# A change to a kernel

A Trainium2 kernel in raw Bass. Each change is traced through the code before it is run; then its result is given, and at the end why.

## The inputs

From the reference program:

~~~python
D_MODEL = 2048
BATCH = 1
SEQ = 256
DEPTH = 2
N_A_LAYERS = DEPTH // 2
N_B_LAYERS = DEPTH - N_A_LAYERS
RWKV_HEAD = 64
RWKV_HEADS = D_MODEL // RWKV_HEAD
D_DECAY_LORA = max(32, int(round(1.8 * D_MODEL ** 0.5 / 32)) * 32)
D_AAA_LORA = max(32, int(round(1.8 * D_MODEL ** 0.5 / 32)) * 32)
D_GATE_LORA = max(32, int(round(0.6 * D_MODEL ** 0.8 / 32)) * 32)
GN_EPS = 64e-5
MOBA_HEAD_DIM = 128
MOBA_HEADS = D_MODEL // MOBA_HEAD_DIM
MOBA_BLOCK = 256
MOBA_TOPK = 3
MOBA_Q_CHUNK = 32
NEG = -1e30
D_FF = ((8 * D_MODEL // 3 + 255) // 256) * 256
ALPHA = (2 * DEPTH) ** 0.25
BETA = (8 * DEPTH) ** -0.25
LN_EPS = 1e-5
kernel_name = "yoco_rwkv7_moba_deepnorm"
_drawn_inputs = setup_inputs
def setup_inputs(seed: int = 0) -> dict:
    key = jax.random.key(seed)
    ks = iter(jax.random.split(key, 40))
    f32 = jnp.float32
    D, F, H, N = D_MODEL, D_FF, RWKV_HEADS, RWKV_HEAD
    A, Bn = N_A_LAYERS, N_B_LAYERS
    HD = MOBA_HEADS * MOBA_HEAD_DIM
    def dense(shape, fan_in, scale=1.0):
        return jax.random.normal(next(ks), shape, f32) * (scale * fan_in ** -0.5)
    def noise(shape, s):
        return jax.random.normal(next(ks), shape, f32) * s
    ratio = jnp.arange(D, dtype=f32) / (D - 1)
    w0_base = -6.0 + 5.0 * ratio ** 0.85 + 0.5
    return {
        "x": jax.random.normal(next(ks), (BATCH, SEQ, D), f32),
        "a_mix": jax.random.uniform(next(ks), (A, 6, D), f32, 0.1, 0.9),
        "a_w_r": dense((A, D, D), D),
        "a_w_k": dense((A, D, D), D),
        "a_w_v": dense((A, D, D), D),
        "a_w_o": dense((A, D, D), D, BETA),
        "a_w0": w0_base[None, :] + noise((A, D), 0.1),
        "a_w1": dense((A, D, D_DECAY_LORA), D, 0.1),
        "a_w2": dense((A, D_DECAY_LORA, D), D_DECAY_LORA, 0.1),
        "a_a0": noise((A, D), 0.1),
        "a_a1": dense((A, D, D_AAA_LORA), D, 0.1),
        "a_a2": dense((A, D_AAA_LORA, D), D_AAA_LORA, 0.1),
        "a_g1": dense((A, D, D_GATE_LORA), D),
        "a_g2": dense((A, D_GATE_LORA, D), D_GATE_LORA),
        "a_k_k": 0.85 + noise((A, D), 0.02),
        "a_k_a": 1.0 + noise((A, D), 0.02),
        "a_r_k": -0.04 + noise((A, H, N), 0.02),
        "a_lnx_w": 1.0 + noise((A, D), 0.02),
        "a_lnx_b": noise((A, D), 0.02),
        "kv_w_k": dense((D, HD), D),
        "kv_w_v": dense((D, HD), D),
        "b_w_q": dense((Bn, D, HD), D),
        "b_w_o": dense((Bn, HD, D), HD, BETA),
        "ffn_w_gate": dense((DEPTH, D, F), D),
        "ffn_w_up": dense((DEPTH, D, F), D),
        "ffn_w_down": dense((DEPTH, F, D), F, BETA),
        "ln1_w": 1.0 + noise((DEPTH, D), 0.02),
        "ln1_b": noise((DEPTH, D), 0.02),
        "ln2_w": 1.0 + noise((DEPTH, D), 0.02),
        "ln2_b": noise((DEPTH, D), 0.02),
    }
def setup_inputs(seed=0):
    import zlib
    import numpy as np
    out = dict(_drawn_inputs(seed))
    spreads = {}
    factors = {'a_w1': 8.0,
     'a_w2': 8.0,
     'a_a0': 5.771,
     'a_a1': 8.0,
     'a_a2': 8.0,
     'a_k_k': 8.0,
     'a_k_a': 8.0,
     'a_r_k': 7.811,
     'a_lnx_w': 8.0,
     'a_lnx_b': 8.0}
    for name, (base, spread) in spreads.items():
        noise = np.random.default_rng([zlib.crc32(name.encode()), seed]).standard_normal(out[name].shape)
        drawn = base * np.exp(spread * noise) if base else spread * noise
        out[name] = __import__('jax').numpy.asarray(drawn.astype(out[name].dtype))
    for name, factor in factors.items():
        out[name] = (out[name] * factor).astype(out[name].dtype)
    return out
~~~

## The kernel

This version passes the check below. Parts that the changes do not touch are left out, as marked.

~~~python
from contextlib import ExitStack
import numpy as np
import concourse.bass as bass
from concourse import mybir
F32 = mybir.dt.float32
F32R = mybir.dt.float32r
ALU = mybir.AluOpType
ACT = mybir.ActivationFunctionType
AX = mybir.AxisListType
P = 128
D = 2048
T = 256
TT = T // P
KT = D // P
NB = 512
# ... lines 16 to 20 left out
RING = 4
# ... lines 22 to 26 left out
CJ = KT // KC
# ... lines 28 to 32 left out
PAIRS = D // P
GROUPS = PAIRS // 2
# ... lines 35 to 52 left out
STEPS = 8
# ... lines 54 to 95 left out
PH = {}
_c = _j = 0
for _name, _jobs, _per in (("proj", 10, CJ), ("wo", NJ, CJ), ("up0", 2 * FB, CJ), ("down0", NJ, CF), ("kvq", 12, CJ),
                           ("ao", NJ, CJ), ("up1", 2 * FB, CJ), ("down1", NJ, CF)):
    assert _c % RING == 0 and _j % 2 == 0
    PH[_name] = (_c, _j)
# ... lines 102 to 104 left out
LANDED = {PH[n][0] + RING + e: e for n in ("up0", "kvq", "up1") for e in range(PLAIN)}
class Count:
    def __init__(self, sem):
        self.sem, self.base, self.n = sem, 0, 0
    def up(self, ins):
        ins.then_inc(self.sem, 1)
# ... lines 111 to 120 left out
def trunk(nc, x, rows, rwkv_rows, lora, w, consts, ln_rows, y):
    with ExitStack() as ctx:
        def sem(name):
            return ctx.enter_context(nc.semaphore(name))
        def sb(name, shape, dt=F32, stack=ctx):
            return stack.enter_context(nc.sbuf_tensor(name, shape, dt))
# ... lines 127 to 134 left out
        bsum = sb("bsum", [P, TT, 2 * PAIRS])
# ... lines 136 to 146 left out
        ident = sb("ident", [P, P])
# ... lines 148 to 150 left out
        with ExitStack() as early:
            big = sb("big", [P, 124 * 256], stack=early)
        with ExitStack() as early:
            held = sb("held", [P, 36 * 256], F32R, stack=early)
        common = sb("common", [P, 36 * 256])
        hThi = sb("hThi", [P, FT, T], F32R)
        hTlo = sb("hTlo", [P, FT, T], F32R)
        ps = ctx.enter_context(nc.psum_tensor("ps", [P, 8, NB], F32))
        def carve(base, at, *shape):
            n = int(np.prod(shape))
            v = base[:, at:at + n]
            if len(shape) == 1:
                return v
            names = "abcd"[:len(shape)]
            return v.rearrange(f"p ({' '.join(names)}) -> p {' '.join(names)}", **{q: n for q, n in zip(names[:-1], shape[:-1])})
        KB = 256
        K_ = carve(big, 0, TT, D)
        L_ = carve(big, 16 * KB, TT, D)
        hw = carve(big, 32 * KB, T)
        ha = carve(big, 33 * KB, T)
        hg = carve(big, 34 * KB, 2, T)
        mtmp = carve(big, 36 * KB, 2, KC, T)
        R_ = carve(big, 40 * KB, TT, D)
        KN_ = carve(big, 56 * KB, TT, D)
        A_ = carve(big, 72 * KB, TT, D)
        xT = carve(big, 88 * KB, KT, T + 1)
        V_ = carve(big, 88 * KB, TT, D)
        xxT = carve(big, 104 * KB + KB // 2, KT, T)
        LK = big[:, 16 * KB:96 * KB].rearrange("p (n x) -> p n x", n=2)
        rowsn = carve(big, 121 * KB, P)
        rowsl = carve(big, 122 * KB, P)
        xn = K_
        w1 = carve(big, 56 * KB, KT, LR)
        a1 = carve(big, 62 * KB, KT, LR)
        g1 = carve(big, 40 * KB, KT, LG)
        mix_w, mix_g = carve(big, 16 * KB, RING2, T), carve(big, 24 * KB, RING2, T)
        mix_a = carve(big, 72 * KB, KT, T)
        warm = carve(big, 36 * KB, T)
        w2 = carve(big, 0, D)
        a2 = carve(big, 8 * KB, D)
# ... lines 191 to 197 left out
        masks = carve(big, 121 * KB, C_CAP - C_TI)
        def mask(at, *shape):
            return carve(masks, at - C_TI, *shape)
        tri_i, ind, eye64 = mask(C_TI, P), mask(C_IND, 2), mask(C_I64, CHUNK)
        mask_lv, mask_ar = mask(C_LM, LEVELS, CHUNK), mask(C_AR, 2 * CHUNK)
        G = [tmp(place, 8 * 4 * CHUNK).rearrange("p (l x t n h c) -> p l x t n h c", l=2, x=2, t=TT, n=2, h=2) for place in ("rec2", "a2t")]
        RI = [tmp(place, 2, 4, 3, CHUNK) for place in ("rec2", "a2t")]
        XT = [tmp(place, 2, 4 * CHUNK) for place in ("rec2", "a2t")]
        X, Z, XS = tmp("rec2", 2, 4 * CHUNK), tmp("rec2", 2, 4 * CHUNK), tmp("rec2", 4 * CHUNK)
        BK = tmp("rec2", 2, 2, TT, P)
        UHW = tmp("a2t", 2, 4, 2, CHUNK)
        MQ = tmp("a2t", 2, 3, P)
        S = tmp("a2t", 2, 3, CHUNK)
        PC = carve(pad_ring, 0, 3, 2, 4)
        y_sq = carve(big, 32 * KB, TT, 2 * P)
        parb, parw = carve(a2t, 28 * KB, 2, 2 * P), carve(a2t, 30 * KB, 2, 2 * P)
        g2p = [tmp("rec2", 2, 2 * P) for _ in range(3)]
        E = carve(big, 36 * KB, 2, TT, 2 * P)
        BH = (A_, K_)
        rk = carve(big, 32 * KB, NB)
        ntmp = carve(big, 36 * KB, TT, NB)
        zf = carve(big, 104 * KB + KB // 2, WHOLE * KC, T)
        rawf = raw[:].rearrange("p s k n -> p s (k n)").rearrange("p s (k n) -> p s k n", k=FK)
        H = carve(common, 0, TT, D)
        Zn = carve(common, 16 * KB, TT, D)
        hF = carve(a2t, KT * T, KT, T)
        gtmp = carve(common, 32 * KB, TT, NB)
        hB = carve(common, 16 * KB, 16, TT, 32)
        hR = carve(common, 20 * KB, 4, 4, TT, 32)
        wb = carve(big, 40 * KB, 2, D)
        wb_last = carve(a2t, 0, 2, D)
        land = carve(big, 88 * KB, PLAIN, KC, NB)
        spare = alo.rearrange("p (s k m) t -> p s k (m t)", s=RING, k=KC)
        done = carve(held, 0, TT, D)
        done_k = [done[:, t, 0:KC * NB].rearrange("p (k n) -> p k n", k=KC) for t in range(TT)]
        held_hi = [spare[:, 0], spare[:, 2], done_k[0], carve(held, 32 * KB, KC, NB)]
        held_lo = [spare[:, 1], spare[:, 3], done_k[1], done[:, :, KC * NB:KC * NB + NB]]
# ... lines 235 to 240 stand in the diff
        PT = [carve(big, (114 + 3 * n) * KB, 2, 3 * P) for n in range(2)]
        cap = carve(big, 120 * KB, 3 * P)
        raw_landed = [sem(f"raw_landed{s}") for s in range(RING)]
        hi_done, split_done, chunk_used = sem("hi_done"), sem("split_done"), sem("chunk_used")
        bank_free = [sem("bank_free0"), sem("bank_free1")]
        x_in = [sem(f"x_in{b}") for b in range(NX)]
        warm_set = sem("warm_set")
        rows_in, lnrows_in, wa2_in, id_in = (sem(n) for n in ("rows_in", "lnrows_in", "wa2_in", "id_in"))
        lora1_in = [sem(f"lora1_in{q}") for q in range(NP)]
        lora1_step = sem("lora1_step")
        xt_made, xt_copied, xx_done, rows_made = (
            sem(n) for n in ("xt_made", "xt_copied", "xx_done", "rows_made"))
        lmix_done, lora1_made, lora1_copied, ones_set, lora2_made, lora2_copied = (
            sem(n) for n in ("lmix_done", "lora1_made", "lora1_copied", "ones_set", "lora2_made", "lora2_copied"))
        mix_done, mixhi_done, act_ready = sem("mix_done"), sem("mixhi_done"), sem("act_ready")
        dve_step = sem("dve_step")
        masks_in, h0_in, wb_in, cap_in = (sem(n) for n in ("masks_in", "h0_in", "wb_in", "cap_in"))
        cum_made, cum_read, decay_done, nat_done = (sem(n) for n in ("cum_made", "cum_read", "decay_done", "nat_done"))
        pc_made, pc_set = sem("pc_made"), sem("pc_set")
        ix_set, iz_made, iz_set, ixt_made, ixt_set, first_set, moved = (
            sem(n) for n in ("ix_set", "iz_made", "iz_set", "ixt_made", "ixt_set", "first_set", "moved"))
        y_centred, y_squared = sem("y_centred"), sem("y_squared")
        names = ("tr_made arT_set bkT_set g_made g_set av_made av_set uhw_made uhw_set "
                 "post_made s_made s_set y_made y_set")
        lq = [{n: sem(f"lane{s}_{n}") for n in names.split()} for s in range(2)]
        zz_done, idle_set, y_normed, pool_step = (sem(n) for n in ("zz_done", "idle_set", "y_normed", "pool_step"))
        parb_in, parw_in = ([sem(f"{n}{s}") for s in range(2)] for n in ("parb_in", "parw_in"))
        g2_in = [sem(f"g2_in{s}") for s in range(3)]
        bonus_set, last_z = sem("bonus_set"), sem("last_z")
        npar_in, rk_in, sq_asked, sq_done = (sem(n) for n in ("npar_in", "rk_in", "sq_asked", "sq_done"))
        fill_landed = [sem(f"fill_landed{s}") for s in range(RING)]
        fill_used, fill_copied = sem("fill_used"), sem("fill_copied")
        ix_turned, xt_kept = sem("ix_turned"), sem("xt_kept")
        nk_done = sem("nk_done")
        gate_made, gate_kept = sem("gate_made"), sem("gate_kept")
        z_tr, z_tr_done = sem("z_tr"), sem("z_tr_done")
        zt_kept, zhi_done, w_used = sem("zt_kept"), sem("zhi_done"), sem("w_used")
        tile_done = sem("tile_done")
        var_set, root_set, half_set = (sem(n) for n in ("var_set", "root_set", "half_set"))
        xhat_done, ln_tr, ln_aff, ln_hi, h_done = (sem(n) for n in ("xhat_done", "ln_tr", "ln_aff", "ln_hi", "h_done"))
        h_blocked, h_landed, hhi_done, hlo_done = (sem(n) for n in ("h_blocked", "h_landed", "hhi_done", "hlo_done"))
# ... lines 282 to 287 stand in the diff
            def chunk(c, s, src):
                if not isinstance(c, int) or c >= RING:
                    sp.wait_ge(split_done, c - (RING - 1))
                sp.dma_start(raw[:, s], src.rearrange("(k p) n -> p k n", p=P)).then_inc(raw_landed[s], 16)
            def stream(c0, mats, kt, col):
                for n, m in enumerate(mats):
                    for j in range(kt // KC):
                        c = n * (kt // KC) + j
                        chunk(c0 + c, c % RING, m[j * KC * P:(j + 1) * KC * P, col])
            def stream_first(c0, m, done):
                for ch in range(CJ):
                    rows = m[ch * KC * P:(ch + 1) * KC * P, 0:NB]
                    if c0 + ch in LANDED:
                        s = ch % RING
                        sp.wait_ge(raw_landed[s], (c0 // RING + 1) * 16)
                        sp.wait_ge(chunk_used, done)
                        sp.dma_start(land[:, ch - RING], rows.rearrange("(k p) n -> p k n", p=P)).then_inc(raw_landed[s], 16)
                    else:
                        chunk(c0 + ch, ch % RING, rows)
            def stream_next(c0, m, cs):
                for ch in range(CJ):
                    rows = m[ch * KC * P:(ch + 1) * KC * P, cs]
                    if ch < PLAIN:
                        sp.wait_ge(chunk_used, c0 - CJ + ch + 1)
                        sp.wait_ge(raw_landed[ch], ((c0 + ch) // RING) * 16)
                        sp.dma_start(raw[:, ch], rows.rearrange("(k p) n -> p k n", p=P)).then_inc(raw_landed[ch], 16)
                    else:
                        chunk(c0 + ch, ch % RING, rows)
            def blocks(c0, mats, kt, n, n0=0):
                per = len(mats) * kt // KC
                if per % RING:
                    with sp.Fori(0, n // 2) as i:
                        for b in range(2):
                            for j in range(kt // KC):
                                c = b * (kt // KC) + j
# ... lines 323 to 326 left out
                else:
                    with sp.Fori(0, n) as i:
                        stream(i * per + c0, mats, kt, bass.ds(i * NB + n0 * NB, NB))
# ... lines 330 to 371 left out
            stream_first(PH["kvq"][0], w["kv_k"], PH["kvq"][0] - RING)
            stream_next(PH["kvq"][0] + CJ, w["kv_k"], slice(NB, 2 * NB))
            blocks(PH["kvq"][0] + 2 * CJ, [w["kv_k"]], KT, NJ - 2, 2)
            for n, m in enumerate(("kv_v", "q")):
                blocks(PH["kvq"][0] + (n + 1) * NJ * CJ, [w[m]], KT, NJ)
# ... lines 377 to 391 left out
        def _(pool):
# ... lines 393 to 473 left out
                    load_b(g)
            for g in range(2, 4):
                finish(g)
                load_w(g + 2)
            bonus(GROUPS - 2)
            for g in range(4, GROUPS - 2):
                finish(g)
                load_w(g + 2)
            bonus(GROUPS - 1)
            finish(GROUPS - 2)
            pool.wait_ge(lq[0]["post_made"], GROUPS)
            wait_aside(6, lq[1]["post_made"], GROUPS)
            pool.wait_ge(chunk_used, PH["wo"][0] + RING)
            nc.gpsimd.dma_start(H, xv).then_inc(h0_in, 16)
            lnw = lambda n: ln_rows[n // 2, n % 2].partition_broadcast(P)
            def load_wb(n, ready, value):
                pool.wait_ge(ready, value)
                nc.gpsimd.dma_start(wb, lnw(n)).then_inc(wb_in, 16)
            def root(n, t):
                pool.wait_ge(var_set, n * TT + t + 1)
                nc.gpsimd.tensor_tensor(rstd[:, t:t + 1], var[:, t:t + 1], small[:, 0:1], ALU.pow).then_inc(root_set, 1)
            load_wb(0, z_tr, KT // KC)
            nc.gpsimd.memset(small[:, 0:1], -0.5).then_inc(half_set, 1)
            pool.wait_ge(half_set, 1)
            def turn_hidden(i):
                pool.wait_ge(h_blocked, i + 1)
                for a in range(4):
                    for q in range(4):
                        nc.gpsimd.dma_start(hR[32 * q:32 * (q + 1), a], hB[32 * a:32 * (a + 1), 4 * q:4 * (q + 1)]).then_inc(h_landed, 16)
            for t in range(TT):
                root(0, t)
            for i in range(FB):
                turn_hidden(i)
            root(1, 0)
# ... lines 508 to 513 stand in the diff
            for i in range(FB, 2 * FB):
                turn_hidden(i)
            pool.wait_ge(chunk_used, PH["down1"][0])
            nc.gpsimd.dma_start(wb_last, lnw(3)).then_inc(wb_in, 16)
            for t in range(TT):
                root(3, t)
        def half(n):
            return slice(n * CHUNK, (n + 1) * CHUNK)
        @block.tensor
        def _(pe):
            mm, tr = nc.tensor.matmul, nc.tensor.transpose
            def chunk(c, ch, parity, kt, hi, lo):
                s = (ch + (CF * parity if kt == FT else 0)) % RING
                pe.wait_ge(split_done, c + (ch + 1))
                for k2 in range(KC):
                    k = ch * KC + k2
                    for t in range(TT):
                        o, tok = ps[:, 2 * parity + t, :], slice(t * P, (t + 1) * P)
                        mm(o, hi[:, k, tok], whi[:, s, k2, :], start=(k == 0), stop=False)
                        mm(o, hi[:, k, tok], wlo[:, s, k2, :], start=False, stop=False)
                        last = mm(o, lo[:, k, tok], whi[:, s, k2, :], start=False, stop=(k == kt - 1))
                last.then_inc(chunk_used, 1)
            def job(c, u, parity, kt, hi, lo):
                pe.wait_ge(bank_free[parity], u + 1)
                for ch in range(kt // KC):
                    chunk(c, ch, parity, kt, hi, lo)
            def last_job(c, u, kt, hi, lo):
                per = kt // KC
                kept = 2 * RING if c + per == CHUNKS else RING
                pe.wait_ge(bank_free[1], u + 1)
                for ch in range(per - kept):
                    chunk(c, ch, 1, kt, hi, lo)
                for t in range(TT):
                    tok = slice(t * P, (t + 1) * P)
                    for ch in range(per - kept, per):
                        s = (ch + (CF if kt == FT else 0)) % RING
# ... lines 550 to 552 left out
                        for k2 in range(KC):
                            k = ch * KC + k2
                            mm(ps[:, 2 + t, :], hi[:, k, tok], wh[:, k2, :], start=False, stop=False)
                            mm(ps[:, 2 + t, :], hi[:, k, tok], wl[:, k2, :], start=False, stop=False)
                            last = mm(ps[:, 2 + t, :], lo[:, k, tok], wh[:, k2, :], start=False, stop=(k == kt - 1))
# ... lines 558 to 561 left out
            def last_two(c, j, kt, hi, lo):
                job(c, j // 2, 0, kt, hi, lo)
                last_job(c + kt // KC, j // 2, kt, hi, lo)
            def first_job(c, u, ready, ready0):
                pe.wait_ge(bank_free[0], u + 1)
# ... lines 567 to 569 left out
            def jobs(c0, j0, n, kt, hi, lo):
                per = kt // KC
                with pe.Fori(0, n // 2) as i:
                    for b in range(2):
                        job(i * (2 * per) + (c0 + b * per), i + j0 // 2, b, kt, hi, lo)
            def x_turned(g):
# ... lines 576 to 578 left out
                for k2 in range(KC):
                    for t in range(TT):
                        k = g * KC + k2
                        last = tr(ps[:, g % 3, k2 * T + t * P:k2 * T + (t + 1) * P], xn[:, t, k * P:(k + 1) * P], ident[:])
                last.then_inc(xt_made, 1)
            def lora_step(k):
# ... lines 585 to 588 left out
                w = mm(ps[0:LR, 4, 0:T], w1[:, k, :], mix_w[:, k % RING2, :], start=(k == 0), stop=last)
                pe.wait_ge(lmix_done, 3 * k + 2)
                a = mm(ps[0:LR, 5, 0:T], a1[:, k, :], mix_a[:, k, :], start=(k == 0), stop=last)
# ... lines 592 to 595 left out
                for m in range(2):
                    g = mm(ps[:, 6 + m, 0:T], g1[:, k, m * P:(m + 1) * P], mix_g[:, k % RING2, :], start=(k == 0), stop=last)
                g.then_inc(lora1_made if last else lora1_step, 1)
            def warm_up(n):
                for _ in range(n):
                    mm(ps[:, 7, 0:T], warm[:, 0:P], warm, start=True, stop=True)
# ... lines 602 to 606 left out
            tr(ps[:, 3, 0:6 * KT], rowsn[0:6 * KT], ident[0:6 * KT, 0:6 * KT]).then_inc(rows_made, 1)
# ... lines 608 to 610 left out
            for k in range(KT):
# ... lines 612 to 614 left out
                if k == 1:
                    pe.wait_ge(lnrows_in, 16)
                    pe.wait_ge(bank_free[0], 1)
                    tr(ps[:, 3, 0:P], rowsl, ident[:]).then_inc(rows_made, 1)
            pe.wait_ge(xt_copied, KT // KC)
            for b in range(2):
                pe.wait_ge(bank_free[b], 1)
            pe.wait_ge(wa2_in, 64)
            pe.wait_ge(ones_set, 2)
            for n in range(2 * NJ):
# ... lines 625 to 629 left out
                for t in range(TT):
                    last = mm(ps[:, LORA_BANKS[n % 3] + t, :], h[0:LR + 1, t * P:(t + 1) * P],
# ... lines 632 to 638 left out
            def decays(g):
# ... lines 640 to 642 left out
                mm(ps[:, 4], tri_i, L_[:, :, cs], start=True, stop=True).then_inc(cum_made, 1)
            def transposes_of(g):
# ... lines 645 to 647 left out
                for a in range(2):
                    for t in range(TT):
                        j = 2 * a + t
                        last = tr(ps[:, 2, j * P:(j + 1) * P], E[:, 0, t, a * P:(a + 1) * P], ident[:])
                last.then_inc(pc_made, 1)
                for a, q in enumerate(lq):
# ... lines 654 to 658 left out
                    for t in range(TT):
                        tr(arT[:, 0, t], KN_[:, t, pairs], ident[:])
                        tr(arT[:, 1, t], R_[:, t, pairs], ident[:])
                    for n in range(2):
                        for t in range(TT):
                            last = tr(bkT[:, n, t], BH[n][:, t, pairs], ident[:])
                    last.then_inc(q["tr_made"], 1)
            def products(g, a):
# ... lines 667 to 669 left out
                for x in range(2):
                    for t in range(TT):
                        for u in range(2):
                            for h in range(2):
                                last = mm(ps[half(u), 4 + 2 * a + h, (x * TT + t) * P:(x * TT + t + 1) * P], BK[half(h), a, x, t, half(u)],
# ... lines 675 to 683 left out
            def values(g):
# ... lines 685 to 688 left out
                crossed(lambda j, h, t, a, u, v: mm(B_of(a)[v, half(j)], G[g % 2][u, a, 1, t, 0, h], V_[u, t, columns(g, a, h)],
# ... lines 690 to 696 left out
            def inner(g, l):
# ... lines 698 to 700 left out
                quarters(lambda j, h, t, a, u, v: mm(ps[v, a, half(j)], G[g % 2][u, a, 0, t, 0, h], X[u, a, half(j)],
                                                     start=True, stop=True)).then_inc(iz_made, 1)
            def outer(g, l):
# ... lines 704 to 710 left out
                quarters(lambda j, h, t, a, u, v: mm(ps[u, 2 * a, (1 - a) * T + j * CHUNK:(1 - a) * T + (j + 1) * CHUNK], Z[v, a, half(j)],
                                                     XS[v, half(j)] if a else XT[g % 2][v, 0, half(j)],
                                                     start=True, stop=True)).then_inc(ixt_made, 1)
            def solutions(g):
# ... lines 715 to 717 left out
                crossed(lambda j, h, t, a, u, v: mm(B_of(a)[v, j * P:(j + 1) * P], XT[g % 2][u, a, half(j)], LK[u, :, t * D + at(g, a, h):t * D + at(g, a, h) + HD],
                                                    start=True, stop=True), "uhw_made")
            def chunks_of(g, a):
# ... lines 721 to 725 left out
                for t, u in ((1, 0), (0, 1)):
                    for h in range(2):
                        mm(bank[u][half(h), 2 * P:2 * P + CHUNK], UHW[half(u), a, h * TT + t, 1], own[half(u), a, 0, t, 1, h],
                           start=True, stop=False, skip_group_check=True)
                    for h in range(2):
                        mm(bank[u][half(h), 2 * P + CHUNK:3 * P], UHW[half(u), a, h * TT + t, 1], A_[half(u), t, columns(g, a, h)],
                           start=False, stop=False, skip_group_check=True)
                def entering(x, t, u, h):
                    to = P if t == 0 else P + CHUNK
                    rhs = V_[half(u), t, columns(g, a, h)] if x else UHW[half(u), a, h * TT + t, 0]
                    mm(bank[u][half(h), to:to + CHUNK], BH[x][half(u), t, columns(g, a, h)], rhs, start=False, stop=False, skip_group_check=True)
                for x in (1, 0):
# ... lines 738 to 740 left out
                    for h in range(2):
                        entering(x, 1, 0, h)
                        if x:
                            mm(bank[1][half(h), 3 * P:3 * P + CHUNK], UHW[half(1), a, h * TT + 1, 1], own[half(1), a, 0, 1, 1, h],
                               start=False, stop=False, skip_group_check=True)
                local(g, a, 0).then_inc(q["post_made"], 1)
            def local(g, a, cross):
                own = G[g % 2]
                for t in range(TT):
                    for x in (1, 0):
                        for u in range(2):
                            h = u ^ cross
                            rhs = V_[half(u), t, columns(g, a, h)] if x else UHW[half(u), a, h * TT + t, 0]
                            last = mm(ps[half(u), 4 + 2 * a + h, half(t)], own[half(u), a, x, t, 1, h], rhs,
                                      start=False, stop=False, skip_group_check=True)
                return last
            def state(g, c, aside=None):
                def entering(a, c):
                    t, u = c // 2, c % 2
                    for h in range(2):
                        last = mm(ps[half(u), 4 + 2 * a + h, half(t)], MQ[half(h), a, (1, 0, 2)[c - 1], half(0)], S[half(h), a, c - 1],
                                  start=False, stop=False, skip_group_check=True)
                    return last
                for a in (1, 0):
# ... lines 765 to 775 left out
                    for h in range(2):
                        last = mm(ps[half(h), 4 + 2 * a + c % 2, at:at + CHUNK], MQ[half(h), a, 2 - c, half(1)], S[half(h), a, c - 1],
                                  start=False, stop=False, skip_group_check=True)
                    last.then_inc(q["s_made"], 1)
# ... lines 780 to 782 left out
            def fill(n):
                for _ in range(n):
# ... lines 785 to 789 left out
                    if kind == "gate":
# ... lines 791 to 793 left out
                        last = mm(ps[:, 3, t * T:(t + 1) * T], hg[:, k, t * P:(t + 1) * P], g2p[g % 3][:, k],
# ... lines 795 to 797 left out
                    else:
# ... lines 799 to 803 left out
                        last = mm(ps[:, 3, t * T:(t + 1) * T], xxT[:, k, t * P:(t + 1) * P], rawf[:, s, k % FK],
# ... lines 805 to 808 left out
            def z_turned(g, bank):
# ... lines 810 to 813 left out
                for k2 in range(KC):
                    for t in range(TT):
                        k = g * KC + k2
                        last = tr(ps[:, bank, k2 * T + t * P:k2 * T + (t + 1) * P], R_[:, t, k * P:(k + 1) * P], ident[:])
                last.then_inc(z_tr, 1)
            part = [0]
            def out_parts(n):
                for _ in range(n):
# ... lines 822 to 825 left out
                    last = mm(ps[:, t, :], zf[:, KC * g + k2, t * P:(t + 1) * P], raw[:, g, k2, :], start=(g == 0 and k2 == 0), stop=False)
# ... lines 827 to 899 left out
            for b in range(2):
                pe.wait_ge(bank_free[b], 6)
# ... lines 902 to 934 left out
            def z_chunk(e):
                b, ch = ZOUT[e]
                if ch == 0:
                    pe.wait_ge(bank_free[b], j // 2 + 1)
                pe.wait_ge(z_tr_done, ZMADE[ch])
                pe.wait_ge(split_done, c + e + 1)
                for k2 in range(KC):
                    k = ch * KC + k2
                    for t in range(TT):
                        o, tok, s = ps[:, 2 * b + t, :], slice(t * P, (t + 1) * P), e % RING
                        mm(o, ahi[:, k, tok], whi[:, s, k2, :], start=(b == 1 and k == 0), stop=False)
                        mm(o, ahi[:, k, tok], wlo[:, s, k2, :], start=False, stop=False)
                        last = mm(o, alo[:, k, tok], whi[:, s, k2, :], start=False, stop=(k == KT - 1))
# ... lines 948 to 953 left out
            def normed_job(n, name):
                c, j = PH[name]
                def turned(t, b):
# ... lines 957 to 959 left out
                    for k2 in range(4):
                        k = 4 * b + k2
                        last = tr(ps[:, 4 + b, k2 * P:(k2 + 1) * P], Zn[:, t, k * P:(k + 1) * P], ident[:])
                    last.then_inc(ln_tr, 1)
                def plain(t, ch):
# ... lines 965 to 967 left out
                    for k2 in range(KC):
                        k = ch * KC + k2
                        last = mm(ps[:, t, :], hF[:, k, tok], raw[:, ch, k2, :], start=(k == 0), stop=False)
# ... lines 971 to 974 left out
                pe.wait_ge(bank_free[0], j // 2 + 1)
                for ch in range(PLAIN):
                    plain(0, ch)
                for b in range(NJ):
                    turned(1, b)
                for ch in range(PLAIN):
                    plain(1, ch)
                for ch in range(PLAIN, CJ):
                    pe.wait_ge(ln_hi, n * CJ + ch - PLAIN + 1)
                    chunk(c, ch, 0, KT, ahi, alo)
                pe.wait_ge(ln_hi, (n + 1) * CJ)
                job(c + CJ, j // 2, 1, KT, ahi, alo)
            def ffn(layer):
                c0, j0 = PH[f"up{layer}"]
                u0 = layer * FB
                normed_job(2 * layer, f"up{layer}")
                with pe.Fori(0, FB - 1) as i:
                    job(i * (2 * CJ) + (c0 + 2 * CJ), i + (j0 // 2 + 1), 0, KT, ahi, alo)
                    job(i * (2 * CJ) + (c0 + 3 * CJ), i + (j0 // 2 + 1), 1, KT, ahi, alo)
                c, j = PH[f"down{layer}"]
                pe.wait_ge(hlo_done, u0 + FB - 1)
                pe.wait_ge(bank_free[0], j // 2 + 1)
                for ch in range(CF):
                    if ch == CF - KC:
                        pe.wait_ge(hlo_done, u0 + FB)
                    chunk(c, ch, 0, FT, hThi, hTlo)
                job(c + CF, j // 2, 1, FT, hThi, hTlo)
                last_two(c + 2 * CF, j + 2, FT, hThi, hTlo)
            ffn(0)
            normed_job(1, "kvq")
            jobs(PH["kvq"][0] + 2 * CJ, PH["kvq"][1] + 2, 6, KT, ahi, alo)
            c, j = PH["kvq"][0] + 2 * NJ * CJ, PH["kvq"][1] + 2 * NJ
            job(c, j // 2, 0, KT, ahi, alo)
            def heads_tr(i):
                pe.wait_ge(bank_free[i // 2 % 2], (j + i // 2) // 2 + 2)
                if i >= 2:
# ... lines 1011 to 1027 stand in the diff
                if i + 1 < STEPS:
                    pe.wait_ge(qkt_set, i + 2)
                for h in range(2):
                    for n in range(3):
                        last = tr(ps[:, 4 + h, n * P:(n + 1) * P], Sm[i % 2][:, h, n * P:(n + 1) * P], ident[:])
                last.then_inc(pt_made, 1)
            def heads_out(i):
                pe.wait_ge(pt_set, i + 1)
                if i + 1 < STEPS:
                    pe.wait_ge(s_read, i + 2)
                else:
                    pe.wait_ge(olo_set, i)
                pt = PT[i % 2]
                for h in range(2):
                    hs = slice((2 * i + h) * P, (2 * i + h + 1) * P)
                    mm(ps[:, 6 + h, 0:T], Vn[:, 0, hs], pt[:, h, 0:2 * P], start=True, stop=False, skip_group_check=True)
                    last = mm(ps[:, 6 + h, P:T], Vn[:, 1, hs], pt[:, h, 2 * P:3 * P], start=False, stop=True, skip_group_check=True)
                last.then_inc(o_made, 1)
            def out_chunk(e):
                b, ch = OUT[e]
                if ch == 0:
                    pe.wait_ge(bank_free[b], PH["ao"][1] // 2 + 1)
                pe.wait_ge(olo_set, ch + 1)
                pe.wait_ge(split_done, PH["ao"][0] + e + 1)
                for k2 in range(KC):
                    k = ch * KC + k2
                    for t in range(TT):
                        o, tok, s = ps[:, 2 * b + t, :], slice(t * P, (t + 1) * P), e % RING
                        mm(o, ahi[:, k, tok], whi[:, s, k2, :], start=(k == 0), stop=False)
                        mm(o, ahi[:, k, tok], wlo[:, s, k2, :], start=False, stop=False)
                        last = mm(o, alo[:, k, tok], whi[:, s, k2, :], start=False, stop=(k == KT - 1))
                last.then_inc(chunk_used, 1)
            def linear(p, n):
                b, ch = p // 2 + 1, p % 2 * 4 + n
                if ch == 0:
                    pe.wait_ge(bank_free[b % 2], (j + b) // 2 + 1)
# ... lines 1064 to 1075 left out
            for p in range(6, STEPS):
# ... lines 1077 to 1086 left out
            probs_tr(STEPS - 1)
            out_chunk(10)
            heads_out(STEPS - 1)
# ... lines 1090 to 1095 left out
        def _(act):
# ... lines 1097 to 1108 left out
            nc.scalar.dma_start(ident[:], consts[:, C_ID:C_ID + P]).then_inc(id_in, 16)
            nc.scalar.dma_start(rowsn[0:6 * KT], rows).then_inc(rows_in, 16)
            nc.scalar.dma_start(rowsl, ln_rows.rearrange("a b n (k p) -> (a b n k) p", p=P)).then_inc(lnrows_in, 16)
            for g in range(KT // KC):
                act.wait_ge(xt_made, g + 1)
                nc.scalar.copy(xT[:, g * KC:(g + 1) * KC, 1:T + 1], ps[:, g % 3, :].rearrange("p (k t) -> p k t", k=KC)).then_inc(xt_copied, 1)
                if g == 0:
                    act.wait_ge(rows_made, 1)
                    nc.scalar.copy(mixT[:], ps[:, 3, 0:6 * KT]).then_inc(bank_free[0], 1)
                elif g == 3:
                    act.wait_ge(rows_made, 2)
                    nc.scalar.copy(lnT[:], ps[:, 3, 0:P]).then_inc(bank_free[1], 1)
            split_hi(0, 0, RING - 1)
            A(nsmall[:, 1:2], ident[:, 0:1], ACT.Tanh)
# ... lines 1123 to 1129 left out
            A(nsmall[:, 0:1], ident[:, 0:1], ACT.Sigmoid)
# ... lines 1131 to 1139 left out
            def project(c0, n, dst, col=0):
                with act.Fori(0, n // 2) as i:
                    for b in range(2):
                        split_hi(i * (2 * CJ) + (c0 + b * CJ + RING), i * (2 * CJ // RING) + (c0 + b * CJ + RING) // RING, CJ)
                        act.wait_ge(chunk_used, i * (2 * CJ) + (c0 + (b + 1) * CJ))
                        nc.scalar.copy(dst[:, :, bass.ds(i * (2 * NB) + (col + b * NB), NB)], ps[:, 2 * b:2 * b + 2, :]).then_inc(bank_free[b], 1)
# ... lines 1146 to 1156 left out
            def evacuate(c0, b, dst):
                act.wait_ge(chunk_used, c0 + (b + 1) * CJ)
                nc.scalar.copy(dst[:, :, b * NB:(b + 1) * NB], ps[:, 2 * (b % 2):2 * (b % 2) + 2, :]).then_inc(bank_free[b % 2], 1)
# ... lines 1160 to 1185 left out
            act.wait_ge(bank_free[0], 6)
            act.wait_ge(bank_free[1], 6)
# ... lines 1188 to 1326 left out
            def quiet_jobs(c0, n, kt):
                per = kt // KC
# ... lines 1329 to 1347 left out
            def held_out():
                act.wait_ge(bank_free[0], (PH["down1"][1] + NJ - 2) // 2 + 2)
# ... lines 1350 to 1355 left out
            def ffn(layer):
# ... lines 1357 to 1364 left out
                A(gtmp, ps[:, 0:2, :], ACT.Silu).then_inc(bank_free[0], 1)
                split_hi(c0 + RING + CJ, c0 // RING + 1 + CJ // RING, CJ)
                act.wait_ge(h_done, (1 if layer == 0 else 3) * TT)
                with act.Fori(0, FB - 1) as i:
# ... lines 1369 to 1373 left out
                    A(gtmp, ps[:, 0:2, :], ACT.Silu).then_inc(bank_free[0], 1)
# ... lines 1375 to 1382 left out
            norm_affine(1, PH["kvq"][0])
            c = PH["kvq"][0]
            split_hi(c + RING, c // RING + 1, CJ + 6)
            act.wait_ge(h_done, 2 * TT)
            for b in range(2):
# ... lines 1388 to 1390 left out
                nc.scalar.copy(Kn[:, :, b * NB:(b + 1) * NB], ps[:, 2 * b:2 * b + 2, :]).then_inc(bank_free[b], 1)
            project(c + 2 * CJ, 2, Kn, 2 * NB)
            project(c + NJ * CJ, NJ, Vn)
            q0 = c + 2 * NJ * CJ
            def keep_q(b):
                act.wait_ge(chunk_used, q0 + (b + 1) * CJ)
                nc.scalar.copy(Qn[:, :, b * NB:(b + 1) * NB], ps[:, 2 * (b % 2):2 * (b % 2) + 2, :]).then_inc(bank_free[b % 2], 1)
# ... lines 1398 to 1420 left out
            for p in range(STEPS):
# ... lines 1422 to 1443 left out
            keep_pt(STEPS - 1)
            split_hi(c + 2, 0, 1)
            keep_out(STEPS - 1)
# ... lines 1447 to 1451 left out
        def _(dve):
# ... lines 1453 to 1469 left out
            def split_lo(c, n, s0=0):
                for ch in range(n):
                    s = (s0 + ch) % RING
                    dve.wait_ge(hi_done, c + (ch + 1))
                    src = land[:, LANDED[c + ch]] if isinstance(c, int) and c + ch in LANDED else raw[:, s]
                    V.tensor_tensor(wlo[:, s], src, whi[:, s].bitcast(F32), ALU.subtract).then_inc(split_done, 1)
# ... lines 1476 to 1482 left out
            for k in range(KT):
# ... lines 1484 to 1487 left out
                if k == 0:
                    dve.wait_ge(bank_free[0], 1)
# ... lines 1490 to 1494 left out
            split_lo(0, RING - 1)
# ... lines 1496 to 1508 left out
            def normalise(n, part):
# ... lines 1510 to 1518 left out
                if part == 0:
                    dve.wait_ge(bank_free[n % 2], 2 + n // 2)
# ... lines 1521 to 1537 left out
            def bonus(n):
                cs = slice(n * NB, (n + 1) * NB)
                dve.wait_ge(bank_free[n % 2], 4 + n // 2)
# ... lines 1541 to 1548 left out
            def quiet(c0, n, kt=KT):
                per = kt // KC
                with dve.Fori(0, n // 2) as i:
                    split_lo(i * (2 * per) + (c0 + RING), 2 * per)
            def splits(c0, b, asides, n=4):
                for part in range(n):
                    split_lo(c0 + b * CJ + RING + 2 * part, 2, 2 * part % RING)
# ... lines 1556 to 1559 left out
            def splits_and_mix(n, m):
                for g in range(CJ):
                    split_lo(n * NJ * CJ - CJ + RING + g, 1, g % RING)
# ... lines 1563 to 1571 left out
            split_lo(RING - 1, 1, RING - 1)
# ... lines 1573 to 1622 left out
            def state(g, c):
                at = P if c == 1 else P + CHUNK
                for a in (1, 0):
                    q = lq[a]
                    dve.wait_ge(q["s_made"], 2 * g + c)
# ... lines 1628 to 1724 left out
            split_lo(c, 1)
            group_norm(GROUPS - 1, 0)
            group_norm(GROUPS - 1, 1)
            split_lo(c + 1, 1, 1)
            z_lo(6, z_bank(6))
            split_lo(c + 2, 1, 2)
            for g in range(WHOLE):
                z_lo(g, zf[:, KC * g:KC * (g + 1)])
            for n in range(2, 6):
                split_lo(c + n + 1, 1, (n + 1) % RING)
                group_norm(GROUPS - 1, n)
            dve.wait_ge(y_normed, GROUPS)
            split_lo(c + 7, 1, 7 % RING)
            finish(GROUPS - 1)
            split_lo(c + 8, 5)
            z_lo(7, z_bank(5))
            def residual(c0, kt, n):
                per = kt // KC
# ... lines 1743 to 1750 left out
                for b in range(NJ):
# ... lines 1752 to 1764 left out
                    V.scalar_tensor_tensor(out=Zn[:, :, cs], in0=H[:, :, cs], scalar=ALPHA, in1=ps[:, 2 * (b % 2):2 * (b % 2) + 2, :],
                                           op0=ALU.mult, op1=ALU.add).then_inc(bank_free[b % 2], 1)
                    dve.wait_ge(bank_free[b % 2], (c_jobs[n] + b) // 2 + 2)
                    for t in range(TT):
                        V.bn_stats(stats[:, t, b, :], Zn[:, t, cs])
            def last_block(c0, kt, n, t):
                c_next = c0 + NJ * kt // KC - (WHOLE if n == 0 else 0)
# ... lines 1772 to 1782 left out
                else:
                    ins.then_inc(bank_free[1], 1)
                    dve.wait_ge(bank_free[1], (c_jobs[n] + NJ - 1) // 2 + 2)
# ... lines 1786 to 1803 left out
            def norm(n, c_prev, kt, c0):
                for t in range(TT):
                    last_block(c_prev, kt, n, t)
# ... lines 1807 to 1812 left out
                split_lo(c0 + PLAIN, 1, PLAIN)
                split_act(n, PLAIN)
                split_lo(c0 + RING - 1, 1, RING - 1)
                split_act(n, RING - 1)
                for g in range(RING, CJ):
                    split_act(n, g)
                    split_lo(c0 + g, 1, g % RING)
# ... lines 1820 to 1829 left out
            def natural_and_split(n, c0):
                c = c0 + CJ
                for t in range(TT):
                    for j in range(2):
                        split_lo(c, 2, c % RING)
                        natural(n, t, j)
                        c += 2
                split_lo(c, c0 + RING + 2 * CJ - c, c % RING)
            def ffn(layer):
                c0, j0 = PH[f"up{layer}"]
                u0 = layer * FB
                def multiply(c_end, up_seen):
                    dve.wait_ge(bank_free[0], up_seen)
                    dve.wait_ge(chunk_used, c_end)
                    V.tensor_tensor(gtmp, gtmp, ps[:, 2:4, :], ALU.mult).then_inc(bank_free[1], 1)
                    dve.wait_ge(bank_free[1], up_seen)
                    for t in range(TT):
                        last = V.transpose(hB[:, :, t], gtmp[:, t].rearrange("p (q i f) -> p q f i", q=4, f=4))
                    last.then_inc(h_blocked, 1)
                def hidden_lo(i, f0):
                    dve.wait_ge(hhi_done, i + 1)
                    V.tensor_tensor(hTlo[:, f0, :].rearrange("p f (t a j) -> p f t a j", t=TT, a=4), hR.rearrange("p a f t j -> p f t a j"),
                                    hThi[:, f0, :].bitcast(F32).rearrange("p f (t a j) -> p f t a j", t=TT, a=4),
                                    ALU.subtract).then_inc(hlo_done, 1)
                natural_and_split(2 * layer, c0)
                with dve.Fori(0, FB - 1) as i:
                    c = i * (2 * CJ) + (c0 + 2 * CJ)
                    multiply(c, i + (j0 // 2 + 2))
                    split_lo(c + RING, CJ)
                    hidden_lo(i + u0, bass.ds(i * 4, 4))
                    split_lo(c + (RING + CJ), CJ)
                multiply(c0 + FB * 2 * CJ, j0 // 2 + FB + 1)
                split_lo(PH[f"down{layer}"][0] + RING, BEHIND)
                hidden_lo(u0 + FB - 1, slice((FB - 1) * 4, FB * 4))
            residual(PH["wo"][0], KT, 0)
            norm(0, PH["wo"][0], KT, PH["up0"][0])
            ffn(0)
# ... lines 1867 to 1873 stand in the diff
            def keep_qkt(i):
# ... lines 1875 to 1881 stand in the diff
                if i >= 2:
                    dve.wait_ge(pt_made, i - 1)
                V.tensor_tensor(sm, ps[:, 6:8, 0:3 * P], cap.unsqueeze(1).broadcast_to([P, 2, 3 * P]), ALU.min).then_inc(s_read, 1)
                dve.wait_ge(s_read, i + 1)
                V.tensor_reduce(mx[:, 0], sm[:, :, 0:P], AX.X, ALU.max)
                then(V.tensor_reduce(mx[:, 1], sm[:, :, P:3 * P], AX.X, ALU.max))
                V.tensor_scalar(mx, mx, NEG / SCALE, -SCALE, ALU.max, ALU.mult).then_inc(nm_set, 1)
            def norm_probs(i):
                sm, rs = Sm[i % 2], asm[i % 2][:, 2]
                dve.wait_ge(p_set, i + 1)
                then(V.reciprocal(rs, asm[i % 2][:, 1]))
                V.tensor_tensor(sm[:, :, 0:P], sm[:, :, 0:P], rs[:, 0].unsqueeze(2).broadcast_to([P, 2, P]), ALU.mult)
                V.tensor_tensor(sm[:, :, P:3 * P], sm[:, :, P:3 * P], rs[:, 1].unsqueeze(2).broadcast_to([P, 2, 2 * P]),
                                ALU.mult).then_inc(p_normed, 1)
            def out_lo(i):
                dve.wait_ge(ohi_set, i + 1)
                V.tensor_tensor(alo[:, 2 * i:2 * i + 2], okept[:, i] if i < KEPT else ps[:, 6:8, 0:T],
                                ahi[:, 2 * i:2 * i + 2].bitcast(F32), ALU.subtract).then_inc(olo_set, 1)
            split_lo(q0 + RING, CJ)
            dve.wait_ge(cap_in, 16)
            for p in range(STEPS):
                at = CJ + 4 * p
                keep_qkt(p)
                ahead(at)
                if p == 5:
                    out_lo(0)
                ahead(at + 1)
                if p == 5:
                    out_lo(1)
                ahead(at + 2)
                maxima(p)
                if p == 5:
                    out_lo(2)
                norm_probs(p)
                ahead(at + 3)
# ... lines 1917 to 1922 left out
            out_lo(STEPS - 1)
# ... lines 1924 to 1965 left out
~~~

## The check

Each version is built for the chip and then run in the instruction-level simulator with its race detector on. The run must end, and the outputs must be finite and agree with the reference within bounds. A version can fail by a data race, a semaphore race, a deadlock, NaN or inf, wrong values, a read of memory that it has not written, or a refusal by the build. The simulator fills memory that was never written with NaN and refuses most reads of bytes that still belong to an earlier tile.

## Change 1, to the kernel above

~~~diff
--- before.py
+++ after.py
@@ -235,6 +235,8 @@
         Kn = carve(big, 40 * KB, TT, D)
         Vn = carve(big, 56 * KB, TT, D)
         Qn = carve(big, 72 * KB, TT, D)
+        KB_ = carve(common, 16 * KB, 4, 2 * PAIRS // 2, TT * 32)
+        KT_ = carve(big, 40 * KB, 4, 2 * PAIRS // 2, TT, 32)
         okept = carve(big, 88 * KB, KEPT, 2, T)
         QKT = [carve(big, (100 + 4 * n) * KB, 2, 4 * P) for n in range(2)]
         Sm = [carve(big, (108 + 3 * n) * KB, 2, 3 * P) for n in range(2)]
@@ -282,6 +284,7 @@
         qk_tr, qkt_set, s_made, nm_set, p_set, p_normed, pt_made, pt_set, o_made, o_kept, ohi_set, olo_set, s_read = (
             sem(n) for n in ("qk_tr", "qkt_set", "s_made", "nm_set", "p_set", "p_normed", "pt_made", "pt_set", "o_made", "o_kept", "ohi_set", "olo_set", "s_read"))
         y_out = sem("y_out")
+        k_blocked, k_landed = sem("k_blocked"), sem("k_landed")
         block = ctx.enter_context(nc.Block())
         @block.sync
         def _(sp):
@@ -508,6 +511,11 @@
             load_wb(1, chunk_used, PH["kvq"][0])
             root(1, 1)
             nc.gpsimd.dma_start(cap, consts[:, C_CAP:C_END]).then_inc(cap_in, 16)
+            pool.wait_ge(k_blocked, 1)
+            for a in range(4):
+                for q in range(4):
+                    nc.gpsimd.dma_start(KT_[32 * q:32 * (q + 1), a].rearrange("p h t j -> p (h t j)"),
+                                        KB_[32 * a:32 * (a + 1), q].rearrange("p h x -> p (h x)")).then_inc(k_landed, 16)
             load_wb(2, qk_tr, STEPS)
             for t in range(TT):
                 root(2, t)
@@ -1011,17 +1019,20 @@
                     pe.wait_ge(pt_set, i - 1)
                 for h in range(2):
                     hs = slice((2 * i + h) * P, (2 * i + h + 1) * P)
-                    for n in range(4):
-                        last = tr(ps[:, 4 + h, n * P:(n + 1) * P], (Qn, Kn)[n // 2][:, n % 2, hs], ident[:])
+                    for t in range(TT):
+                        last = tr(ps[:, 4 + h, t * P:(t + 1) * P], Qn[:, t, hs], ident[:])
                 last.then_inc(qk_tr, 1)
             def scores(i):
                 pe.wait_ge(qkt_set, i + 1)
+                if i == 0:
+                    pe.wait_ge(k_landed, 256)
                 if i >= 2:
                     pe.wait_ge(o_kept if i - 2 < KEPT else olo_set, i - 1)
                 qkt = QKT[i % 2]
                 for h in range(2):
-                    mm(ps[:, 6 + h, 0:P], qkt[:, h, 0:P], qkt[:, h, 2 * P:3 * P], start=True, stop=True)
-                    last = mm(ps[:, 6 + h, P:3 * P], qkt[:, h, P:2 * P], qkt[:, h, 2 * P:4 * P], start=True, stop=True)
+                    kt = KT_[:, :, 2 * i + h].rearrange("p a t j -> p t a j")
+                    mm(ps[:, 6 + h, 0:P], qkt[:, h, 0:P], kt[:, 0], start=True, stop=True)
+                    last = mm(ps[:, 6 + h, P:3 * P], qkt[:, h, P:2 * P], kt, start=True, stop=True)
                 last.then_inc(s_made, 1)
             def probs_tr(i):
                 pe.wait_ge(p_normed, i + 1)
@@ -1867,7 +1878,17 @@
             residual(PH["down0"][0], FT, 1)
             norm(1, PH["down0"][0], FT, PH["kvq"][0])
             natural_and_split(1, PH["kvq"][0])
-            quiet(PH["kvq"][0] + 2 * CJ, 6)
+            quiet(PH["kvq"][0] + 2 * CJ, 4)
+            v2 = PH["kvq"][0] + 6 * CJ
+            for b in range(2):
+                dve.wait_ge(bank_free[b], (PH["kvq"][1] + 2) // 2 + 2)
+            for ch in range(CJ):
+                t, b = ch % 2, ch // 2
+                split_lo(v2 + RING + ch, 1, ch)
+                last = V.transpose(KB_.rearrange("p q h (t j) -> p q h t j", t=TT)[:, :, 4 * b:4 * (b + 1), t],
+                                   Kn[:, t, b * NB:(b + 1) * NB].rearrange("p (h q i) -> p q h i", h=4, q=4))
+            last.then_inc(k_blocked, 1)
+            split_lo(v2 + RING + CJ, CJ)
             q0 = PH["kvq"][0] + 2 * NJ * CJ
             def ahead(at):
                 split_lo(q0 + at + RING, 1, at % RING)
@@ -1875,7 +1896,7 @@
                 dve.wait_ge(qk_tr, i + 1)
                 if i >= 2:
                     dve.wait_ge(s_made, i - 1)
-                V.tensor_copy(QKT[i % 2], ps[:, 4:6, :]).then_inc(qkt_set, 1)
+                V.tensor_copy(QKT[i % 2][:, :, 0:T], ps[:, 4:6, 0:T]).then_inc(qkt_set, 1)
             def maxima(i):
                 sm, mx = Sm[i % 2], asm[i % 2][:, 0]
                 dve.wait_ge(s_made, i + 1)
~~~

### Trace

1. The diff, hunk by hunk.
 - Names: `KB_` is a view of `common` from 16 KB, `[4, 16, 64]`, 4096 words. `KT_` is a view of `big` from 40 KB, `[4, 16, 2, 32]`, also 4096 words.
 - Semaphores: `k_blocked` and `k_landed` are new.
 - Pool queue: between the `cap` load and `load_wb(2, qk_tr, STEPS)` it gains a wait on `k_blocked` and 16 DMAs from `KB_` to `KT_`.
 - PE: `heads_tr` transposes only Q, two tiles per head. `scores` waits `k_landed` 256 at i = 0 and takes its moving operand from `KT_`.
 - DVE: `quiet(..., 6)` becomes `quiet(..., 4)`, two `bank_free` waits, eight single splits each with a `V.transpose`, one `k_blocked` increment, then `split_lo(v2 + RING + CJ, CJ)`.
 - DVE: `keep_qkt` copies only columns 0:T of banks 4 and 5.

2. Do the weight splits still cover every chunk once? D = 2048 and NB = 512 give NJ = 4. The `kvq` phase has 12 jobs of CJ chunks for three matrices. With k = `PH["kvq"][0]`, `quiet(k + 2*CJ, 4)` splits k+2CJ+4 up to k+6CJ+4. The eight new splits run from v2+4 = k+6CJ+4 for CJ chunks, and the last call takes CJ more, ending at k+8CJ+4 = q0+RING. The next printed call begins at `q0 + RING`. Slots: chunk v2+4+ch lies in slot ch % 4, and the call passes `s0 = ch`. That agrees, given CJ = 8, which `ch // 2` reaching 3 over NJ = 4 blocks requires; the KC line is left out, but `p % 2 * 4 + n` in `linear` also runs over eight chunks per job.

3. Is K written before the transposes read it? `bank_free[b]` stands at u+1 before job u of that parity, so after evacuation of job j it is j//2 + 2. The K jobs are j0 to j0+3. The wait is `(PH["kvq"][1] + 2) // 2 + 2`, which is what the copies of jobs j0+2 and j0+3 raise. ACT copies into `Kn` in order, so all four column blocks are there. Can DVE block itself here? Jobs j0+2 and j0+3 need splits up to k+4CJ only, and `quiet` has gone past them. No cycle.

4. Coverage and layout of the transposes. ch = 0: t 0, b 0. ch = 3: t 1, b 1. ch = 7: t 1, b 3. All eight (t, b) pairs occur. The source is `p (h q i) -> p q h i`, the target `[:, :, 4b:4b+4, t]`, both `[128, 4, 4, 32]`. The Trainium skill says the DVE transpose works in 32×32 blocks, so `KB_[32a+i, q, h, t, j]` holds token 128t+32a+j, dim 32q+i of head h. The DMA for (a, q) moves partitions 32a.. of `KB_[:, q]` to partitions 32q.. of `KT_[:, a]`, 1024 contiguous words each side. `KT_` then has head dimension 32q+i on the partitions, and the `p t a j` order gives tokens 128t+32a+j. The values are right.

5. Operands. Moving operand: `[P, 4, 32]` for 128 columns and `[P, 2, 4, 32]` for 256, three free dims, fp32 SBUF; the output stays in one bank. Both transpose operands are SBUF fp32. DMAs touch SBUF only. `k_landed` receives 16 × 16 = 256, the full total, so the wait is met by complete landing only. `QKT[i][:, :, 0:T]` is written with Q and `scores` reads exactly 0:P and P:2P. The unread half being stale is harmless.

6. Does `KB_` clobber live data at common 16..32 KB? That range is `Zn`, with `hB` and `hR`. PE reads `Zn` in `normed_job(1)` before the first K job ends, and the chain PE → `chunk_used` → ACT copy → `bank_free` orders that before the transposes. ACT waits `h_done` 2·TT before its first `Kn` copy, so the natural pass is behind it as well. The later `Zn` writes of `residual` come behind projected output, behind `scores(0)`, hence behind `k_landed`. This closes.

7. Does the DMA into `KT_` hit readers of `Kn`? The two views are the same bytes, 40..56 KB. After the change the readers of `Kn` are the eight transposes. `k_blocked` is raised by the eighth on the in-order DVE, and Pool waits for it. The old PE readers are gone. That overlay is safe.

8. Who else writes big 40..56 KB afterwards? `wb = carve(big, 40 * KB, 2, D)` is 4096 words, also 40..56 KB. Pool runs `load_wb(2, qk_tr, STEPS)`, that is `pool.wait_ge(qk_tr, 8)` and then `nc.gpsimd.dma_start(wb, ...)`. In the old kernel the last PE read of that range was the K transposes of `heads_tr(7)`, whose completion raises `qk_tr` to 8, so the wait covered it. Now the last reads are those of `scores`. Does `qk_tr` = 8 still cover them?

9. Hand trace at i = 7. `heads_tr(7)` raises `qk_tr` to 8. DVE `keep_qkt(7)` waits `qk_tr` ≥ 8, copies, and raises `qkt_set` to 8. Only then can `scores(7)` pass `pe.wait_ge(qkt_set, i + 1)`, and it reads `KT_[:, :, 14]` and `KT_[:, :, 15]`. So `scores(7)` always starts after the very event that releases the `wb` DMA. Nothing on Pool between the 16 DMAs and `load_wb(2)` waits for `s_made` or anything later: `k_blocked` was met long before. PE does not wait on `wb_in` in the printed `scores`, either. The write of all of 40..56 KB and the read of heads 14 and 15 are unordered in both directions.

10. Size of the overlap: head 14 occupies words 14·64..14·64+63 in each of the four a-blocks of 1024 words, inside `wb` on all 128 partitions. The conflict is full. For i = 0 to 5 the read of `KT_` lies well before `heads_tr(7)`; only the tail is exposed.

11. Weighing. No build limit, deadlock or layout fault turned up; the K values would be right up to the last step. The `wb` load is released by a count that no longer stands for the last use of its bytes, and it is unordered with `scores(7)` on every schedule. If the DMA lands first the last two heads would also get wrong scores, but the race detector should report the unordered pair first. The forecast is a data race on big 40..56 KB between the layer-norm row load and the last score matmuls.

Verdict before the run: it fails with a data race (chance of passing: 4 in 100).

### Result

The version failed with a data race.

~~~text
RaceCondition: Single-core race (core 0)
READ(big) without proper synchronization with prior op WRITE(big) that updates wb_in to 48, but this READ only waited on wb_in >= 32. The prior op is SDMA packets on SWDGE queue 0 (qPoolDynamic) engines 0,1,2,3,4,5,6,7,8,9,10,11,12,13,14,15 (#237 on engine 0).
Prior Instruction I-2317 :  PL DMACopy wait:S[qk_tr]>=8 out=[dt.float32@big_set+10240:[[31744, 128], [1, 4096]]] in=[dt.float32@ln_rows_set+8192:[[0, 128], [1, 4096]]] queue=qPoolDynamic mode=Copy oob_is_err=True cce_op=AluOpType.bypass single_packet=False ant_dge_precooked=False  update:S[wb_in]+=16
Current Instruction I-10358 :  PE Matmult wait:S[olo_set]>=6 out=[dt.float32@ps_set+3072:[[4096, 128], [1, 128]]] in=[dt.float32@big_set+11136:[[31744, 128], [1024, 4], [1, 32]], dt.float32@big_set+26624:[[31744, 128], [1, 128]]] start_tensor_calc=True stop_tensor_calc=True tile_size=(128, 128) tile_position=(0, 0) 
~~~

## Trying a fix

Steps 8 to 10 found it. The write `wait:S[qk_tr]>=8` is `load_wb(2, qk_tr, STEPS)`; the read with `wait:S[olo_set]>=6` is `scores(7)`, and offset 11136 = 10240 + 14·64 is head 14. The Pool wait must instead count the last score matmuls, which `s_made` at 8 does.

~~~diff
--- before.py
+++ after.py
@@ -517,5 +517,5 @@
                     nc.gpsimd.dma_start(KT_[32 * q:32 * (q + 1), a].rearrange("p h t j -> p (h t j)"),
                                         KB_[32 * a:32 * (a + 1), q].rearrange("p h x -> p (h x)")).then_inc(k_landed, 16)
-            load_wb(2, qk_tr, STEPS)
+            load_wb(2, s_made, STEPS)
             for t in range(TT):
                 root(2, t)
~~~

Each `scores(i)` raises `s_made` once, on its last matmul, so 8 means that every read of `KT_` is over. Through `scores(0)` it also stands behind `k_landed` at 256 and so behind the 16 writes of `KT_`. No printed wait of PE before `scores(7)` needs `wb_in`, so no cycle shows. The remaining risk is an overlap of `KB_` or of the row load with a use in a left-out line, hidden so far by this race. Chance of passing: 88 in 100.

The patched version passed the check.

The run confirms that the `s_made` wait clears the reported race and that no fault hidden behind it shows in the simulator; the patched version was not run on a chip. The patch cures the fault and keeps all of change 1. It gives up the overlap of the row load with the work that lies between `qk_tr` 8 and `s_made` 8. The wait need not be on `s_made` itself, as the try has it: `s_read` at 8 would also do, since `maxima(7)` raises it behind its own wait for `s_made` at 8.

## Why change 1 failed

The deciding rule comes from the code: the wait before an overwrite must follow the last reader. Before the change the last readers of K were the transposes of `heads_tr(7)`, whose own increment brought `qk_tr` to 8, so the old wait protected `wb`. The ordering is equally missing on a chip, so `ln_rows` values could replace K for heads 14 and 15; how often is not run.

The trace in hindsight. The forecast was right. Steps 8 and 9 decided it, and they hold: the alias of `wb` and `KT_`, then `qk_tr` 8 preceding `scores(7)`.

Step 10's "the read of `KT_` lies well before `heads_tr(7)`" for i = 0 to 5 follows from `pe.wait_ge(pt_set, i - 1)` in `heads_tr`, if `pt_set` is raised only after `probs_tr`, whose wait on `p_normed` stands behind `s_made`; the ACT lines that raise `pt_set` are left out. Step 2 takes CJ = 8 while the KC line is left out, though `ch // 2` over four blocks supports it.

The patched version differs only in the `load_wb` wait, so the simulator accepts the transposed layout, the split counts and the `k_landed` total of 256; that settles nothing about the chip.

To carry over. When a change moves the last read of a buffer to a later stage, look up every view that shares its bytes and check that the count releasing the next write is reached only after the new last reader has finished, whether that reader raises it or something ordered after that reader does.
